# A change to a kernel

A Trainium2 kernel in Tile. Each change is traced through the code before it is run; then its result is given, and at the end why.

## The inputs

From the reference program:

~~~python
D_MODEL = 1024
BATCH = 1
SEQ = 512
DEPTH = 1
BLOCK = 128
EPS = 1e-6
MLA_HEADS = 8
MLA_NOPE = 64
MLA_ROPE = 32
MLA_V = 64
MLA_KV_RANK = 256
ROPE_THETA = 10000.0
DIL_PATTERNS = ((128, 1), (512, 4), (2048, 16))
N_DIL_GROUPS = 3
DIL_HEADS = 8
DIL_HEAD_DIM = 64
N_EXPERT_GROUPS = 4
EXPERTS_PER_GROUP = 8
N_EXPERTS = N_EXPERT_GROUPS * EXPERTS_PER_GROUP
TOP_K_EXPERT = 2
D_FF_EXPERT = 256
MLA_Q_COLS = MLA_HEADS * (MLA_NOPE + MLA_ROPE)
DIL_COLS = 3 * N_DIL_GROUPS * DIL_HEADS * DIL_HEAD_DIM
GATE_COLS = 2 * D_MODEL
IN_COLS = MLA_Q_COLS + MLA_KV_RANK + MLA_ROPE + DIL_COLS + GATE_COLS
DEPTH_2 = 2
HEAD_DIM = 64
MOBA_HEADS = 8
SB_HEADS = 8
MOBA_WIDTH = MOBA_HEADS * HEAD_DIM
SB_WIDTH = SB_HEADS * HEAD_DIM
ATTN_IN = 3 * (MOBA_WIDTH + SB_WIDTH)
ATTN_OUT = MOBA_WIDTH + SB_WIDTH
MOBA_BLOCK = 256
MOBA_TOPK = 3
MOBA_Q_CHUNK = 32
SB_Q_BLOCK = 128
ROPE_THETA_2 = 500000.0
ROPE_DIMS = HEAD_DIM // 4
GDN_HEADS = 8
GDN_HEAD_DIM = 128
GDN_CONV = 4
def setup_inputs(seed=0):
    out = dict(first_inputs(seed))
    for name, value in second_inputs(seed + 1).items():
        if name != "x":
            out[name + "_2"] = value
    return out
def setup_inputs(seed=0):
    import zlib
    import numpy as np
    out = dict(_drawn_inputs(seed))
    spreads = {}
    factors = {'norm_attn': 4.388,
     'b_gate': 8.0,
     'norm_ckv': 5.895,
     'q_norm_mla': 8.0,
     'k_norm_mla': 8.0,
     'q_norm_dil': 8.0,
     'k_norm_dil': 5.146,
     'b_router_group': 59.16,
     'b_router_expert': 21.522,
     'norm_mix_g_2': 3.19,
     'norm_ffn_g_2': 13.592,
     'gdn_norm_g_2': 26.694,
     'norm_ffn': 5.57}
    for name, (base, spread) in spreads.items():
        noise = np.random.default_rng([zlib.crc32(name.encode()), seed]).standard_normal(out[name].shape)
        drawn = base * np.exp(spread * noise) if base else spread * noise
        out[name] = jnp.asarray(drawn.astype(out[name].dtype))
    for name, factor in factors.items():
        out[name] = (out[name] * factor).astype(out[name].dtype)
    return out
~~~

## The kernel

This version passes the check below. Parts that the changes do not touch are left out, as marked.

~~~python
import math
from contextlib import ExitStack
from itertools import zip_longest
import numpy as np
import concourse.bass as bass
import concourse.tile as tile
from concourse import mybir
F32 = mybir.dt.float32
F32R = mybir.dt.float32r
BF = mybir.dt.bfloat16
I32 = mybir.dt.int32
AF = mybir.ActivationFunctionType
OP = mybir.AluOpType
# ... lines 14 to 18 left out
NT = 4
D = 1024
KD = 8
def shape_constants():
# ... lines 23 to 46 left out
    at = {}
# ... lines 48 to 55 left out
class Model:
    def __init__(self, tc, I, out):
        self.tc, self.nc, self.I, self.out = tc, tc.nc, I, out
        self.slots = 64
# ... lines 60 to 71 left out
    def ps(self, tag, name=None, bufs=None, dt=F32, shape=(128, 512)):
        return self.psum.tile(list(shape), dt, name=name or tag, tag=tag,
                              bufs=bufs or {"acc": 3, "s": 2, "t": 2, "o": 1}[tag])
# ... lines 75 to 80 left out
        raw = cut(self.wraw.tile([128, 1024], F32, name="wraw"))
# ... lines 82 to 107 left out
    def proj_tok(self, w, c0, ncols, nk, lhs, consume, tail=3, keep=0):
# ... lines 109 to 117 left out
            accs = {t: self.ps("acc" if t < 3 else "s", name=f"acc{t}") for t in range(NT)}
# ... lines 119 to 125 left out
                accs[t] = self.ps("acc", name="acc")
# ... lines 127 to 146 left out
    def rsqrt_mean(self, pool, ss, n, width, name):
        nc = self.nc
        ms = pool.tile([128, width], F32, name=name + "m")
        rs = pool.tile([128, width], F32, name=name + "r")
# ... lines 151 to 153 left out
    def norm_tile(self, pool, h, src, grow):
# ... lines 155 to 157 left out
        rs = self.rsqrt_mean(pool, ss, D, 1, "nt_")
        nc.vector.scalar_tensor_tensor(h, src, rs[:, :1], grow, op0=OP.mult, op1=OP.mult)
        return rs
    def norm_T(self, pool, t, src, A, B, dst, bufs=2):
# ... lines 162 to 167 left out
        rs = self.rsqrt_mean(self.small, ss, D, 1, "nt_")
# ... lines 169 to 214 left out
        nc.scalar.activation(c, r, AF.Sin, scale=-1.0, bias=self.halfpi[:, :1])
        return s, c
    def run(self, at):
        tc, nc, I = self.tc, self.nc, self.I
        self.at = at
        with ExitStack() as ctx:
            E = self.E = ctx.enter_context
            cp = self.cp = E(tc.tile_pool(name="const", bufs=1))
            self.wraw = E(tc.tile_pool(name="wraw", bufs=3))
            self.whl = E(tc.tile_pool(name="whl", bufs=4))
            self.small = E(tc.tile_pool(name="small", bufs=2))
# ... lines 226 to 229 left out
            self.hp = self.hctx.enter_context(tc.tile_pool(name="hT", bufs=1))
# ... lines 231 to 244 left out
            self.one = cp.tile([128, 1], F32, name="one")
# ... lines 246 to 306 left out
    def first_mix(self):
        tc, nc, I = self.tc, self.nc, self.I
# ... lines 309 to 312 left out
        right = dict(side="right", reuse_waits="tile")
        lhs = lambda k, t: (hh[:, k, t * 128:(t + 1) * 128], hl[:, k, t * 128:(t + 1) * 128])
        rhs = lambda k: (hh[:, k], hl[:, k])
        with ExitStack() as ctx:
            E = ctx.enter_context
            kp = E(tc.tile_pool(name="keep", bufs=1, **right))
            oA = (kp.tile([128, 4, T], F32R, name="oAh"), kp.tile([128, 4, T], F32R, name="oAl"))
            with tc.tile_pool(name="nrm", bufs=2, **right) as np_:
# ... lines 321 to 329 left out
            dp = left.enter_context(tc.tile_pool(name="dil", bufs=2, reuse_waits="tile"))
            dil = Dilated(self, ap, dp, w_in, H)
            with tc.tile_pool(name="soft", bufs=1, reuse_waits="tile") as sp:
# ... lines 333 to 336 left out
            with tc.tile_pool(name="dilq", bufs=1, **right) as qp:
# ... lines 338 to 356 left out
                    ps = self.ps("acc", name="gps")
# ... lines 358 to 365 left out
            with tc.tile_pool(name="dilr", bufs=1, **right) as rp:
                dil.combine(rp, oB)
            X = self.new_x()
# ... lines 369 to 371 left out
            mp = E(tc.tile_pool(name="merge", bufs=2, **right))
            M = self.new_h()
# ... lines 374 to 391 left out
        r = self.wraw.tile([128, 1024], F32, name="wraw")[:n, :128]
# ... lines 393 to 402 left out
        nc, I = self.nc, self.I
        m = self.wraw.tile([128, 1024], F32, name="wraw")[:, :I["masks"].shape[1]]
# ... lines 405 to 424 left out
        nc, I = self.nc, self.I
# ... lines 426 to 428 left out
            raw = self.wraw.tile([128, 1024], F32, name="wraw")
# ... lines 430 to 440 left out
                nc.tensor.matmul(p[32 * g:32 * g + 32, :256], self.cst("ones")[:, :32],
                                 self.acc_ada[:, g * 256:(g + 1) * 256], start=True, stop=True)
# ... lines 443 to 466 left out
    def ada_norm(self, pool, l, part, t, bufs=2):
# ... lines 468 to 471 left out
    def add_out(self, pool, w, nk, lhs, gate, after):
        nc, X = self.nc, self.X
        for c in range(2):
            sl = slice(c * 512, c * 512 + 512)
            def consume(t, ps):
# ... lines 477 to 482 left out
    def second_mix(self):
        tc, nc, I, X = self.tc, self.nc, self.I, self.X
        right = dict(side="right", reuse_waits="tile")
        w_in = I["attn_w_in_2"][0]
        with tc.tile_pool(name="nrm2", bufs=2, **right) as np_:
# ... lines 488 to 492 left out
        with ExitStack() as ctx:
            E = ctx.enter_context
# ... lines 495 to 503 left out
            mp = mctx.enter_context(tc.tile_pool(name="moba", bufs=1, **right))
            wp = mctx.enter_context(tc.tile_pool(name="mobaw", bufs=2, **right))
# ... lines 506 to 521 left out
            def roped(a, evict):
                def consume(t, ps):
# ... lines 524 to 548 left out
            def v_proj(a):
                V = self.new_v(ap)
                def consume(t, ps):
# ... lines 552 to 554 left out
            V = v_proj(2)
# ... lines 556 to 569 left out
                    ps = self.ps("acc", name="sps")
# ... lines 571 to 582 left out
            V = v_proj(5)
# ... lines 584 to 609 left out
            tp = E(tc.tile_pool(name="attn", bufs=2, reuse_waits="tile"))
# ... lines 611 to 617 left out
    def stick_pair(self, ap, sp, q, k, V, p, oB):
        nc = self.nc
        banks = [[(0, 0)], [(1, 0)], [(0, 1), (0, 3)], [(1, 1), (1, 3)], [(0, 2), (1, 2)]]
        Z, at = [], {}
        for b, jobs in enumerate(banks):
            z = self.ps(("acc", "s", "acc", "s", "acc")[b], name="Z")
# ... lines 624 to 658 left out
        for b, jobs in enumerate(banks):
            for s, j in jobs:
                _, o, n = at[s, j]
# ... lines 662 to 676 left out
    def ffn(self, l, after):
        tc, nc, I = self.tc, self.nc, self.I
        right = dict(side="right", reuse_waits="tile")
# ... lines 680 to 683 left out
        with tc.tile_pool(name="hid", bufs=1, **right) as hp, tc.tile_pool(name="hidw", bufs=2, **right) as wp:
# ... lines 685 to 687 left out
            for f in range(NF):
# ... lines 689 to 695 left out
                for j in range(2):
# ... lines 697 to 702 left out
                    self.proj_feat(u, KD, rhs, p)
                    ps.append(p)
                s = wp.tile([128, T], F32, name="ao")
# ... lines 706 to 709 left out
            self.add_out(wp, I["ffn_w_out_2"][l], NF,
# ... lines 711 to 713 left out
    def gdn(self):
        tc, nc, I = self.tc, self.nc, self.I
        right = dict(side="right", reuse_waits="tile")
# ... lines 717 to 719 left out
        NH, C = 8, 128
        xd = self.dram.tile([128, NT, D], F32, name="xd")
        nc.sync.dma_start(xd, self.X)
        self.xctx.close()
        rowd = self.dram.tile([2, NH, T], F32, name="rowd")
        with ExitStack() as ctx:
            E = ctx.enter_context
            mp = E(tc.tile_pool(name="gmain", bufs=1, **right))
            tile_ = lambda nm: mp.tile([128, NH, T], F32, name=nm)
            K, Q, V, X = (tile_(n) for n in ("gk", "gq", "gv", "gx"))
            sp = E(tc.tile_pool(name="gsmall", bufs=1, **right))
            lp = E(tc.tile_pool(name="glev", bufs=1, **right))
# ... lines 732 to 746 left out
            raw = self.wraw.tile([128, 1024], F32, name="wraw")[:, :128].rearrange("p (k n) -> p k n", k=KD)
            nc.sync.dma_start(raw, w_in[:, 4096:4112].rearrange("(k p) n -> p k n", p=128))
            uh = self.whl.tile([128, 1024], F32R, name="whi")[:, :128].rearrange("p (k n) -> p k n", k=KD)
            ul = self.whl.tile([128, 1024], F32R, name="wlo")[:, :128].rearrange("p (k n) -> p k n", k=KD)
# ... lines 751 to 753 left out
            for h in range(3):
                u = self.unit(w_in[:, (8 + h) * 128:(9 + h) * 128].rearrange("(k p) n -> p k n", p=128), KD, 128)
                first.append((u, self.ps("acc", name="gps")))
            self.feat_start(first + [((uh, ul), gab[:16])], KD, rhs)
# ... lines 758 to 764 left out
            def decay():
# ... lines 766 to 771 left out
                nc.vector.tensor_tensor(xs[:, :, :8], pv[:, :, :8], dtb[:, None, :].to_broadcast([128, NT, 8]), op=OP.add)
                nc.vector.tensor_scalar(xs[:, :, 8:], pv[:, :, 8:], -1.0, None, op0=OP.mult)
                nc.scalar.activation(sf, xs, AF.Abs)
                nc.scalar.activation(sf, sf, AF.Exp, scale=-1.0)
                nc.scalar.activation(sf, sf, AF.Ln, bias=self.one[:, :1])
                nc.vector.scalar_tensor_tensor(sf, xs, 0.0, sf, op0=OP.max, op1=OP.add)
                nc.scalar.activation(beta, lbeta, AF.Exp, scale=-1.0)
                g = small("gg")
                nc.vector.scalar_tensor_tensor(g, sf[:, :, :8], -1.0, ea[:, None, :].to_broadcast([128, NT, 8]),
# ... lines 781 to 783 left out
                nc.tensor.matmul(ps[:, 32:64], self.cst("ones"), flat(g), start=True, stop=True)
# ... lines 785 to 795 left out
            def proj(f, consume):
                if f in first:
                    return consume(first[f])
                u = self.unit(w_in[:, f * 128:(f + 1) * 128].rearrange("(k p) n -> p k n", p=128), KD, 128)
                ps = self.ps("acc", name="gps")
                self.proj_feat(u, KD, rhs, ps)
                consume(ps)
            def conved(f, dst):
                def consume(ps):
                    y = cw.tile([128, T], F32, name="gy")
                    w = lambda i: conv[:, i * 24 + f:i * 24 + f + 1]
                    nc.scalar.activation(y, ps, AF.Copy, scale=w(3))
# ... lines 808 to 811 left out
                proj(f, consume)
            def with_norms(f0, dst, extra, between=None):
                SS = self.ps("o", name="gss")
                sqs = []
                for h in range(NH):
# ... lines 817 to 819 left out
                    sqs.append(sq)
# ... lines 821 to 841 left out
            def expo(e, col):
                self.masked = nc.gpsimd.tensor_tensor(e, e, mask[:, None, :].to_broadcast([128, 4, C]), op=OP.add)
# ... lines 844 to 883 left out
            def substitute(count):
                for j in steps[:count]:
                    n = 32 - j
                    tv = V[:, 4, j % 2 * 256:][:, :j * n].rearrange("p (i m) -> p i m", i=j)
                    nc.vector.tensor_tensor(tv, U[:, :j, j:j + 1].to_broadcast([128, j, n]),
                                            W[:, j:j + 1, j:].to_broadcast([128, j, n]), op=OP.mult)
                    nc.vector.tensor_tensor(W[:, :j, j:], W[:, :j, j:], tv, op=OP.subtract)
                del steps[:count]
            Xv = X.rearrange("p h (n c) -> p h n c", n=NT)
            with tc.issue_after(self.masked.ins):
                nc.gpsimd.memset(X, 0.0)
# ... lines 895 to 904 left out
            def between(h):
# ... lines 906 to 908 left out
                elif h < 6:
# ... lines 910 to 924 left out
            def merge(h):
# ... lines 926 to 933 left out
                nc.scalar.activation(u, v4(p), AF.Copy)
# ... lines 935 to 947 left out
                nc.scalar.activation(u[hi, :, lo], p[hi, :, lo], AF.Copy)
# ... lines 949 to 953 left out
            def merges(*heads):
                for _ in zip_longest(*(merge(h) for h in heads)):
# ... lines 956 to 958 left out
            for i, h in enumerate(order):
# ... lines 960 to 964 left out
                nc.scalar.activation(V[:, h], p, AF.Copy)
# ... lines 966 to 972 left out
            Z = BT
            def gate(h):
                def consume(ps):
# ... lines 976 to 978 left out
                proj(24 + h, consume)
            rp = E(tc.tile_pool(name="grec", bufs=2, **right))
            S = E(tc.tile_pool(name="gS", bufs=1, **right)).tile([128, NH, C], F32, name="gS")
            h4 = lambda p: p.rearrange("p (h c) -> p h c", h=4)
            def chunk(n, h0):
                ch = slice(n * C, (n + 1) * C)
                hs = range(h0, h0 + 4)
                e = rp.tile([128, 4, C], F32, name="gea2")
                nc.gpsimd.dma_start(e, drow(1, h0, n * C, [[T, 4], [1, C]]))
                expo(e, lambda i: col[:, n, h0 + i:h0 + i + 1])
                KQ = self.ps("acc", name="gKQ")
                for i, h in enumerate(hs):
                    nc.tensor.matmul(h4(KQ)[:, i], K[:, h, ch], Q[:, h, ch], start=True, stop=True)
                at = rp.tile([128, 4, C], F32, name="gat")
                nc.vector.tensor_tensor(at, h4(KQ), e, op=OP.mult)
                if n:
                    KS = self.ps("s", name="gKS")
                    r = rp.tile([128, 4, C], F32, name="gr")
# ... lines 997 to 1004 left out
                vn = rp.tile([128, 4, C], F32, name="gvn")
                nc.vector.tensor_tensor(vn, h4(VN), beta[:, n, h0:h0 + 4, None].to_broadcast([128, 4, C]), op=OP.mult)
                if n < NT - 1:
# ... lines 1008 to 1010 left out
                    kt = rp.tile([128, 4, C], F32, name="gkt")
                    nc.vector.tensor_tensor(kt, h4(p), kd[:, n, h0:h0 + 4, None].to_broadcast([128, 4, C]), op=OP.mult)
# ... lines 1013 to 1017 left out
                if n:
                    for i, h in enumerate(hs):
                        nc.scalar.activation(o[:, i], h4(QS)[:, i], AF.Copy, scale=eq[:, n, h:h + 1])
                if n < NT - 1:
                    SU = self.ps("acc", name="gSU")
# ... lines 1023 to 1030 left out
                AV = self.ps("acc", name="gAV")
                for i, h in enumerate(hs):
                    nc.tensor.matmul(h4(AV)[:, i], at[:, i], vn[:, i], start=True, stop=True)
                if n:
                    nc.vector.tensor_tensor(o, o, h4(AV), op=OP.add)
                else:
                    nc.scalar.activation(o, h4(AV), AF.Copy)
            def level(n, h0):
                o = Vv[:, h0:h0 + 4, n]
                sq = rp.tile([128, 4, C], F32, name="gr")
                nc.scalar.activation(sq, o, AF.Square)
                ss = rp.tile([128, 4], F32, name="goss")
                nc.vector.tensor_reduce(ss, sq, axis=AX.X, op=OP.add)
                rs = self.rsqrt_mean(rp, ss, C, 4, "go")
                nc.gpsimd.tensor_tensor(o, o, rs[:, :, None].to_broadcast([128, 4, C]), op=OP.mult)
# ... lines 1046 to 1080 left out
            M = self.new_h()
# ... lines 1082 to 1091 left out
        X = self.new_x(side="right")
        hctx = ExitStack()
        self.hp = hctx.enter_context(tc.tile_pool(name="hT2", bufs=1, **right))
        for t in range(NT):
            nc.sync.dma_start(X[:, t], xd[:, t])
        with tc.tile_pool(name="gout", bufs=1, **right) as op_:
            row = self.mod_row(op_, 1, 2, "gate")
            self.add_out(op_, I["gdn_w_out_2"][0], KD,
# ... lines 1100 to 1103 left out
    def new_x(self, **where):
        self.xctx = ExitStack()
        self.X = self.xctx.enter_context(
            self.tc.tile_pool(name="X", bufs=1, reuse_waits="tile", **where)).tile([128, NT, D], F32, name="X")
        return self.X
    def finish(self, pool, t):
        nc, I = self.nc, self.I
        if t == 0:
            self.fin = [x.bitcast(F32).rearrange("p k n -> p (k n)") for x in self.new_h()]
            self.fg = self.bcast_row(self.adap, I["final_norm_g_2"], D, "adaacc")
        h = self.fin[t // 2][:, t % 2 * D:(t % 2 + 1) * D]
        halves = [slice(c * 512, c * 512 + 512) for c in range(2)]
        ss = [self.small.tile([128, 1], F32, name="nt_s") for c in range(2)]
        for c, sl in enumerate(halves):
            nc.scalar.activation(h[:, sl], self.X[:, t, sl], AF.Square, accum_out=ss[c])
        s = self.small.tile([128, 1], F32, name="nss")
        nc.gpsimd.tensor_tensor(s, ss[0], ss[1], op=OP.add)
        rs = self.rsqrt_mean(self.small, s, D, 1, "nt_")
        for sl in halves:
            nc.vector.scalar_tensor_tensor(h[:, sl], self.X[:, t, sl], rs[:, :1], self.fg[:, sl], op0=OP.mult, op1=OP.mult)
            nc.sync.dma_start(self.out[0, t * 128:(t + 1) * 128, sl], h[:, sl])
    def moe(self):
        tc, nc, I, X = self.tc, self.nc, self.I, self.X
        right = dict(side="right", reuse_waits="tile")
        SL = self.slots
        NP, NR = 16, 8
        NS = 13
        self.ada_rate = 0
        M = self.M
        h2d = self.dram.tile([T, D], F32, name="h2d")
        with ExitStack() as ctx:
            E = ctx.enter_context
# ... lines 1136 to 1141 stand in the diff
            fetched = {}
            slots = {8: [rawp.tile([128, 2, 1024], F32, name="eraw") for z in range(NR)],
# ... lines 1144 to 1150 stand in the diff
            queue += [(t, 0, "y") for t in range(NT)]
            size = lambda u: 8 if u[0] in "gy" else 4
            def load(raw, e, u, n):
                part = lambda nm: e(nm).rearrange("(p k) n -> p (k n)", p=128)[:, u:u + n]
                if len(raw.shape) > 2:
                    for j, nm in enumerate(("w_gate", "w_up")):
                        nc.sync.dma_start(raw[:, j], part(nm))
                    return raw.rearrange("p j (k n) -> p k j n", n=256)
                nc.sync.dma_start(raw, part("w_down"))
                return raw.rearrange("p (c n) -> p c n", c=2)
            def gather(x, at):
                nc.gpsimd.indirect_dma_start(
                    out=x, out_offset=None, in_=h2d, in_offset=bass.IndirectOffsetOnAxis(ap=at, axis=0),
                    bounds_check=T - 1, oob_is_err=False)
                return x
            def fetch():
                for job in list(queue):
                    q, i, u = job
                    free = slots[size(u)]
                    if u == "y":
                        free = [r for r in free if not any(r is x for x in kept)]
                    if not free or u == "x" and not routed or u == "y" and len(sent) < NS:
                        continue
                    queue.remove(job)
                    raw = free[0]
                    slots[size(u)] = [r for r in slots[size(u)] if r is not raw]
                    if u == "y":
                        for j in range(2):
                            r = (j * NT + q) * 128
                            nc.sync.dma_start(raw[:, j], self.yd[r:r + 128, :])
                        got = raw
                    elif u == "x":
                        got = gather(raw, gidx[:, q:q + 1])
                    else:
# ... lines 1185 to 1190 stand in the diff
                    return [fetched[q, i, f"d{u - 4}"][1] for i in range(2)]
# ... lines 1192 to 1198 stand in the diff
                fetch()
            grow = self.bcast_row(one, I["norm_ffn"][0], D, "mgrow")
            wr = one.tile([128, KD, 36], F32, name="wr")
            nc.gpsimd.dma_start(wr[:, :, :4], I["w_router_group"][0].rearrange("(k p) n -> p k n", p=128))
            nc.gpsimd.dma_start(wr[:, :, 4:], I["w_router_expert"][0].rearrange("(k p) n -> p k n", p=128))
            gc = self.col(one, I["norm_ffn"][0], 128, KD, "gc")
            nc.vector.tensor_tensor(wr, wr, gc[:, :, None].to_broadcast([128, KD, 36]), op=OP.mult)
            br = one.tile([128, 36], F32, name="br")
            for dst, a in ((br[:, :4], I["b_router_group"][0]), (br[:, 4:], I["b_router_expert"][0])):
                nc.gpsimd.dma_start(dst, bass.AP(tensor=a.tensor, offset=a.offset, ap=[[0, 128], [1, a.shape[0]]]))
            iota, tok = self.cst("iota"), self.cst("tok")
            lg = one.tile([128, NT, 4 + 4 + 32], F32, name="lg")
            nc.vector.memset(lg[:, :, :4], -3e38)
            gm = one.tile([128, NT, 8], F32, name="gm")
            ex = one.tile([128, NT, 8], F32, name="ex")
            oh = kp.tile([128, NT, 2, 32], F32, name="ohe")
            both = one.tile([128, NT, 32], F32, name="both")
# ... lines 1216 to 1221 stand in the diff
                if SL < 64:
                    nc.vector.memset(at, 0.0)
                if w:
                    rw = pool.tile([128, 1], F32, name="rw", bufs=3)
                    nc.vector.tensor_scalar(rw, r, float(-w * SL), None, op0=OP.add)
                    r = rw
                nc.vector.tensor_scalar(at[:, :SL], iota[:, :SL], r, val, op0=OP.is_equal, op1=OP.mult)
                return at
            def gather_rows(pool, w, t, ps, val):
                for j in range(2):
                    at = slot_row(pool, w, t, j, val(j))
# ... lines 1233 to 1238 stand in the diff
                nc.gpsimd.dma_start(h2d[t * 128:(t + 1) * 128, :], h)
                def rest():
                    hT = rp.tile([128, KD, 128], F32, name="h2T")
                    for half in range(2):
                        p = self.ps("t", name="h2p")
                        for k in range(4):
                            c = (half * 4 + k) * 128
                            nc.tensor.transpose(p[:, k * 128:(k + 1) * 128], X[:, t, c:c + 128], self.ident)
                        pv = p.rearrange("p (k n) -> p k n", k=4)
                        if half:
                            nc.scalar.activation(hT[:, 4:], pv, AF.Copy)
# ... lines 1250 to 1252 left out
                    for k in range(KD):
                        nc.tensor.matmul(ps[:, :36], hT[:, k], wr[:, k], start=k == 0, stop=k == KD - 1)
                    pr = rps[:, 32 * t:32 * t + 32]
                    if t:
                        nc.tensor.matmul(pr, self.cst("ones"), pre[:, t - 1], start=True, stop=False)
                    tile_ = lambda n, shape, dt=F32: rp.tile([128] + shape, dt, name=n)
                    nc.vector.scalar_tensor_tensor(lg[:, t, 4:], ps[:, :36], rs[:, :1], br, op0=OP.mult, op1=OP.add)
# ... lines 1260 to 1265 left out
                    nc.vector.tensor_scalar(out, iota[:, 4:8], gif[:, :1], -3e38, op0=OP.not_equal, op1=OP.mult)
                    em = tile_("em", [4, 8])
                    nc.vector.tensor_tensor(em, lg[:, t, 8:].rearrange("p (g i) -> p g i", g=4),
                                            out[:, :, None].to_broadcast([128, 4, 8]), op=OP.add)
# ... lines 1270 to 1272 left out
                    nc.vector.max_index(ei, ex[:, t], em)
                    eif = tile_("eif", [2])
                    nc.vector.tensor_copy(eif, ei[:, :2])
                    nc.vector.tensor_tensor(oh[:, t], iota[:, None, :32].to_broadcast([128, 2, 32]),
                                            eif[:, :, None].to_broadcast([128, 2, 32]), op=OP.is_equal)
                    nc.vector.tensor_tensor(both[:, t], oh[:, t, 0], oh[:, t, 1], op=OP.add)
                    if t:
                        nc.vector.tensor_tensor(pre[:, t], pre[:, t - 1], both[:, t], op=OP.add)
# ... lines 1281 to 1286 stand in the diff
                    gather_rows(rp, 0, t, tps[:, :16], lambda j: tok[:, t + NT * j:t + NT * j + 1])
                return rest
            for c in range(2):
                sl = slice(c * 512, c * 512 + 512)
                def consume(t, ps):
                    nc.vector.tensor_tensor(X[:, t, sl], X[:, t, sl], ps, op=OP.add)
                    if c and t == 0:
                        fetch()
                    return route(t) if c else None
                self.proj_tok(I["w_out"][0], c * 512, 512, KD,
                              lambda k, t: (M[0][:, k, t * 128:(t + 1) * 128], M[1][:, k, t * 128:(t + 1) * 128]), consume)
            kept += [v[:, 2 * i:2 * i + 2] for v in (self.hp.tile([128, 4, 1024], F32, name=n) for n in ("hhi", "hlo"))
                     for i in range(2)]
            slots[8] += kept
            slots[4] += [self.whl.tile([128, 1024], F32, name=n) for i in range(4) for n in ("whi", "wlo")]
            fetch()
            self.flush()
            def tokens(ps, gidx, gf, to=None):
                nc.vector.tensor_scalar(gf, ps, 0.0, 1e6, op0=OP.is_equal, op1=OP.mult)
                nc.vector.scalar_tensor_tensor(gf, ps, -1.0, gf, op0=OP.add, op1=OP.add)
                if to is not None:
                    nc.vector.tensor_copy(to, gf)
                    second = one.tile([128, 16], F32, name="second")
# ... lines 1310 to 1318 left out
            nc.tensor.matmul(total, self.cst("ones"), pre[:, NT - 1], start=True, stop=True)
            most = kp.tile([128, 1], F32, name="most")
            nc.vector.reduce_max(most, total, axis=AX.X)
            mosti = kp.tile([128, 1], I32, name="mosti")
            nc.vector.tensor_copy(mosti, most)
            ng = one.tile([128, NT, 1], F32, name="ng")
            nc.vector.tensor_scalar(ng, gm[:, :, :1], -1.0, None, op0=OP.mult)
            gs = one.tile([128, NT], F32, name="gs")
            ge = one.tile([128, NT, 4], F32, name="ge")
            for t in range(NT):
                nc.scalar.activation(ge[:, t], lg[:, t, 4:8], AF.Exp, bias=ng[:, t, :], accum_out=gs[:, t:t + 1])
            e2 = one.tile([128, NT], F32, name="e2")
            nc.vector.tensor_tensor(e2, ex[:, :, 1], ex[:, :, 0], op=OP.subtract)
            nc.scalar.activation(e2, e2, AF.Exp)
            dn = one.tile([128, NT], F32, name="dn")
# ... lines 1334 to 1336 left out
            nc.vector.tensor_tensor(cw[:, 1], cw[:, 0], e2, op=OP.mult)
            tp.close()
            wp = E(tc.tile_pool(name="moew", bufs=2, **right))
            bp = E(tc.tile_pool(name="moeb", bufs=1, **right))
            span = bp.tile([128, T], F32, name="span")
            def pair(get, then, gf_, wg_, to_=None):
                if to_ is None:
                    oh = wp.tile([128, T], F32R, name="oh", bufs=1)
# ... lines 1345 to 1352 stand in the diff
                    pv = p.rearrange("p (k n) -> p k n", k=4)
                    if half:
                        nc.vector.tensor_copy(xT[:, 4:], pv)
                    else:
                        nc.scalar.activation(xT[:, :4], pv, AF.Copy)
                then("x")
                yield
                def products(out, a, k, us, kk, start, stop):
# ... lines 1361 to 1363 left out
                ps = self.ps("acc", name="eps_")
                for u in range(4):
                    us = get(u)
                    for kk in range(2):
                        k = 2 * u + kk
                        products(ps, xT, k, us, kk, k == 0, k == KD - 1)
# ... lines 1370 to 1372 left out
                sg = wp.tile([128, 256], F32, name="sg", bufs=1)
# ... lines 1374 to 1379 left out
                eT = wp.tile([128, 2, 128], F32, name="eT", bufs=1)
                nc.scalar.activation(eT, p[:, :256].rearrange("p (k n) -> p k n", k=2), AF.Copy)
# ... lines 1382 to 1389 left out
                if to_ is not None:
                    y = wp.tile([128, D], F32, name="y")
                    nc.scalar.activation(y[:, :512], py[0], AF.Copy, scale=wg_)
                    nc.vector.tensor_scalar(y[:, 512:], py[1], wg_, None, op0=OP.mult)
                    nc.gpsimd.indirect_dma_start(
                        out=self.yd, out_offset=bass.IndirectOffsetOnAxis(ap=to_, axis=0), in_=y, in_offset=None,
                        bounds_check=2 * T - 1, oob_is_err=False)
                    sent.append(True)
                    return
                yh = wp.tile([128, 2, 512], F32R, name="yh", bufs=1)
                yl = wp.tile([128, 2, 512], F32R, name="yl", bufs=1)
                for c in range(2):
                    nc.scalar.activation(yh[:, c], py[c], AF.Copy, scale=wg_)
# ... lines 1403 to 1405 left out
                for t in range(NT):
                    for c in range(2):
                        ps = self.ps("acc", name="cps")
# ... lines 1409 to 1411 left out
                        nc.vector.tensor_tensor(X[:, t, sl], X[:, t, sl], ps, op=OP.add)
# ... lines 1413 to 1415 left out
            for t in range(NT):
                nc.vector.tensor_scalar(span[:, t * 128:t * 128 + 128], iota, 128.0 * t, None, op0=OP.add)
            with tc.If(cnt > SL):
                with tc.tile_pool(name="ovf", bufs=1, side="right") as fp:
                    for w in range(1, T // SL):
                        tabs = [fp.tile([128, 16], dt, name=n) for n, dt in (("fg", I32), ("fs", F32), ("fw", F32))]
# ... lines 1422 to 1428 left out
                        with tc.For_i(0, NP) as q:
# ... lines 1430 to 1432 left out
                            raw = lambda: self.wraw.tile([128, 1024], F32, name="wraw")
# ... lines 1434 to 1437 left out
                                load(raw(), w(i), 1024 * (u - 4), 1024) for i in range(2)]
                            for _ in pair(get, lambda u: None, *cols[1:]):
                                pass
            nc.scalar.activation(most, most, AF.Silu)
            for t in range(NT):
                gather_rows(bp, 0, t, tps[:, 16:32], weight(t))
            nc.vector.tensor_copy(wgt, tps[:, 16:32])
            before, now = iter(()), None
# ... lines 1446 to 1453 stand in the diff
                                  *(v[:, q:q + 1] for v in (gf, wgt, dest)[:3 if q < NS else 2]))
            for q in range(NP + 1):
                now = now or make(q)
                if q == 0:
                    go(now), go(now)
                after = make(q + 1) if q < NP - 1 else iter(())
                for g in (after, now, before, now, before, now, before, now, after, before, before, before):
                    go(g)
                before, now = now, after
                if q == NP - 1:
                    for t in range(NT):
                        y = take(t, "y")
                        for j in range(2):
                            nc.vector.tensor_tensor(X[:, t], X[:, t], y[:, j], op=OP.add)
                        done(t, "y")
    def mla(self, ap, sp, w_in, lhs, oA, right, dil):
        tc, nc, I = self.tc, self.nc, self.I
        with tc.tile_pool(name="mla", bufs=1, **right) as mp, tc.tile_pool(name="mlaw", bufs=2, **right) as wp, \
                tc.tile_pool(name="more", bufs=1, **right) as self.more:
            gkv = self.bcast_row(mp, I["norm_ckv"][0], 256, "gkv")
            zero = self.adap.tile([128, D], F32, name="adaacc")
            nc.gpsimd.memset(zero, 0.0)
            self.yd = self.dram.tile([2 * T, D], F32, name="yd")
# ... lines 1477 to 1480 left out
            def ckv_consume(t, ps):
                junk = wp.tile([128, 4, 96], F32, name="qsq").rearrange("p h d -> p (h d)")[:, :256]
                ss = wp.tile([128, 1], F32, name="css")
                nc.scalar.activation(junk, ps[:, :256], AF.Square, accum_out=ss)
                nc.scalar.activation(kr[:, t], ps[:, 256:288], AF.Copy)
                nc.scalar.activation(junk[:, :32], kr[:, t], AF.Square, accum_out=krs[:, t:t + 1])
                rs = self.rsqrt_mean(wp, ss, 256, 1, "c")
                cn = wp.tile([128, 4, 96], F32, name="qx").rearrange("p h d -> p (h d)")[:, :256]
                nc.vector.scalar_tensor_tensor(cn, ps[:, :256], rs[:, :1], gkv, op0=OP.mult, op1=OP.mult)
# ... lines 1490 to 1497 left out
            self.proj_tok(w_in, 768, 288, KD, lhs, ckv_consume, keep=1)
# ... lines 1499 to 1510 left out
            for nm in ("q", "k"):
                g = self.bcast_row(mp, I[nm + "_norm_mla"][0], 96, "g" + nm)
                rope[nm] = tabs = [mp.tile([128, NT, 32], F32, name=f"rt{nm}{i}") for i in range(2)]
                for tb, src in zip(tabs, (cs, sn)):
                    for z in range(2):
                        lo = 64 + 16 * z
                        nc.vector.tensor_tensor(tb[:, :, 16 * z:16 * z + 16], src,
                                                g[:, None, lo:lo + 16].to_broadcast([128, NT, 16]), op=OP.mult)
# ... lines 1519 to 1524 left out
            V = self.new_v(ap)
            def heads_T(x, nh, h0, t, dst, gc):
# ... lines 1527 to 1529 left out
                nc.scalar.activation(dst[:, h0:h0 + nh, t * 128:(t + 1) * 128],
                                     p[:96].rearrange("p (h n) -> p h n", h=nh), AF.Copy, scale=gc[:, :1])
            def q_chunk(c, qT):
                def consume(t, ps):
                    x = wp.tile([128, 4, 96], F32, name="qx")
                    v = ps[:, :384].rearrange("p (h d) -> p h d", h=4)
                    nc.scalar.activation(x, v, AF.Copy)
                    sq = wp.tile([128, 4, 96], F32, name="qsq")
                    nc.scalar.activation(sq, x, AF.Square)
                    ss = wp.tile([128, 4], F32, name="qss")
                    nc.vector.tensor_reduce(ss, sq, axis=AX.X, op=OP.add)
                    rs = self.rsqrt_mean(wp, ss, 96, 4, "q")
                    nc.vector.tensor_tensor(x, x, rs[:, :, None].to_broadcast([128, 4, 96]), op=OP.mult)
                    self.rope_tok(nc.gpsimd, wp, x[:, :, 64:], *(r[:, t, None, :].to_broadcast([128, 4, 32]) for r in rope["q"]))
                    return lambda: heads_T(x, 4, 0, t, qT, gcol["q"])
                self.proj_tok(w_in, 384 * c, 384, KD, lhs, consume, keep=1)
            def kv_chunk(c, kT):
                def consume(t, ps):
                    v = ps.rearrange("p (h d) -> p h d", h=4)
                    nc.scalar.activation(V[:, t, 4 * c:4 * c + 4], v[:, :, 64:], AF.Copy)
                    x = wp.tile([128, 4, 96], F32, name="qx")
                    nc.scalar.activation(x[:, :, :64], v[:, :, :64], AF.Copy)
                    sq = wp.tile([128, 4, 96], F32, name="qsq")
                    nc.scalar.activation(sq[:, :, :64], x[:, :, :64], AF.Square)
                    ss = wp.tile([128, 4], F32, name="qss")
                    nc.vector.tensor_reduce(ss, sq[:, :, :64], axis=AX.X, op=OP.add)
                    nc.vector.tensor_scalar(ss, ss, krs[:, t:t + 1], None, op0=OP.add)
                    rs = self.rsqrt_mean(wp, ss, 96, 4, "q")
                    nc.vector.tensor_tensor(x[:, :, :64], x[:, :, :64], rs[:, :, None].to_broadcast([128, 4, 64]), op=OP.mult)
                    nc.vector.tensor_tensor(x[:, :, 64:], kr[:, t, None, :].to_broadcast([128, 4, 32]),
                                            rs[:, :, None].to_broadcast([128, 4, 32]), op=OP.mult)
                    return lambda: heads_T(x, 4, 0, t, kT, gcol["k"])
                clhs = lambda k, t: (cT[0][:, k, t * 128:(t + 1) * 128], cT[1][:, k, t * 128:(t + 1) * 128])
                self.proj_tok(I["w_ukv"][0], 512 * c, 512, 2, clhs, consume, keep=1)
# ... lines 1564 to 1584 left out
class Dilated:
    def __init__(self, M, ap, dp, w_in, H):
        self.M, self.ap, self.dp, self.w_in, self.H = M, ap, dp, w_in, H
        nc, cp, I = M.nc, M.cp, M.I
        self.qT, self.kT, self.V = {}, {}, {}
    def load_gains(self):
        nc, I = self.M.nc, self.M.I
# ... lines 1592 to 1598 left out
        M, nc = self.M, self.M.nc
# ... lines 1600 to 1611 left out
    def normed(self, g, a, evict):
        M, nc, dp = self.M, self.M.nc, self.dp
        def consume(t, ps):
# ... lines 1615 to 1618 left out
            nc.vector.tensor_reduce(ss, sq, axis=AX.X, op=OP.add)
            rs = M.rsqrt_mean(dp, ss, 64, 8, "d")
            x = dp.tile([128, 8, 64], F32, name="dx")
            nc.vector.tensor_tensor(x, v, rs[:, :, None].to_broadcast([128, 8, 64]), op=OP.mult)
# ... lines 1623 to 1629 left out
        M.proj_tok(self.w_in, 1056 + (a * 3 + g) * 512, 512, KD, self.lhs(g), consume, keep=1)
    def q(self, g, pool):
# ... lines 1632 to 1637 left out
        def evict(t, p):
            sl = slice(t * 128, t * 128 + 128)
            nc.scalar.activation(q[:64, :, 0, sl], p[:64], AF.Copy, scale=self.gains[:64, 0, g:g + 1])
            nc.vector.tensor_scalar(q[64:, :, 1, sl], p[64:], self.gains[64:, 0, g:g + 1], None, op0=OP.mult)
        self.normed(g, 0, evict)
    def k(self, g):
        nc = self.M.nc
        k = self.kT[g] = self.dp.tile([128, 4, T], F32, name="dk", bufs=1)
        def evict(t, p):
            nc.scalar.activation(k[:, :, t * 128:t * 128 + 128], p, AF.Copy, scale=self.gains[:, 1, g:g + 1])
        self.normed(g, 1, evict)
    def v(self, g):
        M, nc = self.M, self.M.nc
        V = self.V[g] = M.new_v(self.ap)
        def consume(t, ps):
            nc.scalar.activation(V[:, t].rearrange("p h d -> p (h d)"), ps, AF.Copy)
        M.proj_tok(self.w_in, 1056 + (6 + g) * 512, 512, KD, self.lhs(g), consume)
# ... lines 1655 to 1660 left out
    def pair(self, g, p):
        M, nc, dp, ap = self.M, self.M.nc, self.dp, self.ap
# ... lines 1663 to 1668 left out
        for job in jobs:
# ... lines 1670 to 1680 left out
            nc.vector.reduce_max(mx[:, :nj], Sv, axis=AX.X)
# ... lines 1682 to 1695 left out
            for j, (s, i) in enumerate(job):
                for b in range(n // 128):
                    z = len(blocks)
                    nc.tensor.transpose(PT[:, z * 128:(z + 1) * 128], Pv[:, j, b * 128:(b + 1) * 128], M.ident)
                    blocks.append((s, i, i - (n // 128 - 1) + b))
# ... lines 1701 to 1711 left out
    def combine(self, bp, oB):
        M, nc = self.M, self.M.nc
# ... lines 1714 to 1721 left out
        nc.vector.tensor_tensor(w, m, mx[:, None].to_broadcast([128, 3, NT, 8]), op=OP.subtract)
# ... lines 1723 to 1729 left out
        nc.vector.tensor_tensor(w, w, z[:, None].to_broadcast([128, 3, NT, 8]), op=OP.mult)
        oT = self.oT
        for p in range(4):
            for g in range(3):
                r = bp.tile([128, NT, 2, 64], F32, name="drep", bufs=3)
                src = w[:, g, :, 2 * p:2 * p + 2, None].to_broadcast([128, NT, 2, 64])
                if g % 2:
                    nc.vector.tensor_copy(r, src)
                else:
                    nc.scalar.activation(r, src, AF.Copy)
# ... lines 1740 to 1746 left out
_INS = ["x", "positions", "norm_attn", "w_in", "b_gate", "norm_ckv", "w_ukv", "q_norm_mla", "k_norm_mla",
        "q_norm_dil", "k_norm_dil", "w_o_mla", "w_o_dil", "w_out", "norm_ffn", "w_router_group",
# ... lines 1749 to 1752 left out
def kernel(**inputs):
    import concourse.bacc as bacc
    from concourse.bass_utils import run_bass_kernel_spmd
    consts, at = shape_constants()
    nc = bacc.Bacc("TRN2", target_bir_lowering=False, num_devices=1)
    arrays, I = {}, {}
    for name in _INS + list(consts):
        a = np.ascontiguousarray(consts[name] if name in consts else inputs[name])
        arrays[f"in_{name}_dram"] = a
        I[name] = nc.dram_tensor(f"in_{name}_dram", a.shape, mybir.dt.from_np(a.dtype), kind="ExternalInput").ap()
    out = nc.dram_tensor("out_0_dram", (1, T, D), F32, kind="ExternalOutput").ap()
    with tile.TileContext(nc) as tc:
        Model(tc, I, out).run(at)
    r = run_bass_kernel_spmd(nc, [arrays], core_ids=[0])
    return r.results[0]["out_0_dram"]
~~~

## The check

Each version is built for the chip and then run in the instruction-level simulator with its race detector on. The run must end, and the outputs must be finite and agree with the reference within bounds. A version can fail by a data race, a semaphore race, a deadlock, NaN or inf, wrong values, a read of memory that it has not written, or a refusal by the build. The simulator fills memory that was never written with NaN and refuses most reads of bytes that still belong to an earlier tile. Tile gives a tile its slot at its first write; tiles of one tag take their slots in the order in which the code first writes them, while other ready work may be reordered; a deadlock over slots is found when the kernel is built.

## Change 1, to the kernel above

~~~diff
--- before.py
+++ after.py
@@ -1136,6 +1136,7 @@
             kp = E(tc.tile_pool(name="moek", bufs=1, **right))
             rawp = E(tc.tile_pool(name="moeraw", bufs=NR, **right))
             one4 = E(tc.tile_pool(name="moerow", bufs=1, **right))
+            xp = E(tc.tile_pool(name="moex", bufs=2, **right))
             tp = ExitStack()
             rp = tp.enter_context(tc.tile_pool(name="rout", bufs=2, **right))
             one = tp.enter_context(tc.tile_pool(name="rout1", bufs=1, **right))
@@ -1144,7 +1145,7 @@
                      4: [one4.tile([128, 1024], F32, name="erow")]}
             queue, kept, routed, sent = [], [], [], []
             for q in range(NP + 1):
-                if 2 < q < NP - 1:
+                if 3 < q < NP - 1:
                     queue.append((q + 1, 0, "x"))
                 queue += [(q - z, i, u) for z, u in ((0, "g0"), (1, "d0"), (0, "g1"), (1, "d1"))
                           for i in range(2) if 0 <= q - z < NP]
@@ -1185,6 +1186,8 @@
                         got = load(raw, lambda nm: I[nm][0][2 * q + i], 1024 * int(u[1]), 1024)
                     fetched[q, i, u] = raw, got
             def take(q, u):
+                if (q, u) == (0, "x"):
+                    return None
                 if u in ("x", "y"):
                     return fetched[q, 0, u][1]
                 if u > 3:
@@ -1192,7 +1195,7 @@
                 r = u % 2 * 2
                 return [fetched[q, i, f"g{u // 2}"][1][:, r:r + 2] for i in range(2)]
             def done(q, u):
-                if u in (0, 2):
+                if u in (0, 2) or (q, u) == (0, "x"):
                     return
                 name = {1: "g0", 3: "g1", 4: "d0", 5: "d1"}.get(u, u)
                 slots[size(name)] += [fetched.pop((q, i, name))[0] for i in range(1 if name in ("x", "y") else 2)]
@@ -1216,6 +1219,10 @@
             pre = one.tile([128, NT, 32], F32, name="pre")
             rank = kp.tile([128, NT, 2], F32, name="rank")
             rps, tps = self.ps("o", name="rps"), self.ps("s", name="tps")
+            gk = one.tile([128, KD], F32, name="gk")
+            nc.gpsimd.dma_start(gk, I["norm_ffn"][0].rearrange("(p k) -> p k", k=KD))
+            xT0 = xp.tile([128, KD, 128], F32, name="xT")
+            x0, placed = [], []
             def slot_row(pool, w, t, j, val):
                 at = pool.tile([128, 64], F32, name="at", bufs=3)
                 r = rank[:, t, j:j + 1]
@@ -1233,6 +1240,32 @@
                     e = oh[:, t, j].rearrange("p (q i) -> p i q", i=2)
                     for i in range(2):
                         nc.tensor.matmul(ps[64 * i:64 * i + 64], at, e[:, i], start=j + t == 0, stop=j + t == NT)
+            def first_tokens(t, rs, pr):
+                w = rp.tile([128, 2], F32, name="fw")
+                nc.vector.tensor_scalar(w, both[:, t, :2], rs[:, :1], None, op0=OP.mult)
+                at = rp.tile([128, 2], F32, name="fr")
+                nc.vector.tensor_copy(at, pr[:, :2])
+                ones = rp.tile([128, 2, 64], F32, name="fo")
+                if SL < 64:
+                    nc.vector.memset(ones, 0.0)
+                for i in range(2):
+                    nc.vector.tensor_scalar(ones[:, i, :SL], iota[:, :SL], at[:, i:i + 1], w[:, i:i + 1],
+                                            op0=OP.is_equal, op1=OP.mult)
+                placed.append(ones.rearrange("p i s -> p (i s)"))
+                if t == 0:
+                    return
+                if t == 1:
+                    x0.extend(self.ps("acc", name="xp0") for half in range(2))
+                for z in range(0 if t == 1 else t, t + 1):
+                    for k in range(KD):
+                        nc.tensor.matmul(x0[k // 4][:, k % 4 * 128:k % 4 * 128 + 128], X[:, z, k::8], placed[z],
+                                         start=z == 0, stop=z == NT - 1)
+                if t < NT - 1:
+                    return
+                for k in range(4):
+                    nc.scalar.activation(xT0[:, k], x0[0][:, k * 128:k * 128 + 128], AF.Copy, scale=gk[:, k:k + 1])
+                nc.vector.tensor_tensor(xT0[:, 4:], x0[1].rearrange("p (k n) -> p k n", k=4),
+                                        gk[:, 4:, None].to_broadcast([128, 4, 128]), op=OP.mult)
             def route(t):
                 h = rp.tile([128, D], F32, name="nh")
                 rs = self.norm_tile(rp, h, X[:, t], grow)
@@ -1281,6 +1314,7 @@
                     else:
                         nc.vector.tensor_copy(pre[:, 0], both[:, 0])
                     nc.tensor.matmul(pr, self.cst("below"), both[:, t], start=t == 0, stop=True)
+                    first_tokens(t, rs, pr)
                     rm = tile_("rm", [2, 32])
                     nc.vector.tensor_tensor(rm, oh[:, t], pr[:, None, :].to_broadcast([128, 2, 32]), op=OP.mult)
                     nc.vector.tensor_reduce(rank[:, t], rm, axis=AX.X, op=OP.add)
@@ -1345,8 +1379,8 @@
                     nc.gpsimd.tensor_scalar(oh, span, gf_, None, op0=OP.is_equal)
                 yield
                 x = get("x")
-                xT = wp.tile([128, KD, 128], F32, name="xT")
-                for half in range(2):
+                xT = xT0 if x is None else xp.tile([128, KD, 128], F32, name="xT")
+                for half in range(0 if x is None else 2):
                     p = self.ps("t", name="xp")
                     for k in range(4):
                         nc.tensor.transpose(p[:, k * 128:k * 128 + 128], x[:, half * 4 + k::8], self.ident)
@@ -1446,8 +1480,8 @@
             go = lambda g: next(g, None)
             xg = bp.tile([128, 1024], F32, name="xg")
             nc.gpsimd.memset(xg, 0.0)
-            slots[4] += [self.wraw.tile([128, 1024], F32, name="wraw") for _ in range(3)] + [xg]
-            queue[:0] = [(q, 0, "x") for q in range(4)]
+            slots[4] += [xg] + [self.wraw.tile([128, 1024], F32, name="wraw") for _ in range(3)]
+            queue[:0] = [(q, 0, "x") for q in range(1, 5)]
             routed.append(True)
             fetch()
             make = lambda q: pair(lambda u: take(q, u), lambda u: done(q, u),
~~~

### Trace

1. Hunks in order.
   - Pool `moex` (`xp`, 2 bufs, right side), opened before `rout`.
   - Gather jobs: `3 < q < NP - 1` replaces `2 < q`.
   - `take`/`done`: special case for `(0, "x")`.
   - New `gk` [128, 8] in `one`, `xT0` [128, 8, 128] from `xp`, lists `x0` and `placed`.
   - `first_tokens`: `rp` tiles `fw`, `fr`, `fo`; two PSUM tiles of tag `acc`; matmuls from `X` and `placed`; evacuation into `xT0`.
   - Call of `first_tokens` after the `below` matmul.
   - `pair`: `xT` from `xp`, or `xT0` without transposes.
   - `slots[4]` puts `xg` first; initial gathers are `range(1, 5)`.

2. Space. `xp` holds 2 x 4 KiB, which were `wp`'s `xT` slots, so the expert phase keeps its total. The routing phase gains 8 KiB, plus about 1 KiB for `fo` and a few dozen bytes. The pools it precedes there (`rout`, `rout1`) close at `tp.close()`, after which `moew` and `moeb` hold `y` (8 KiB), `yh`, `yl` (8 KiB), `span`, `xg`, `oh` and more. The full total cannot be formed because tiles of the routing pools are left out; nothing printed shows the routing phase overtaking the later one.

3. Job list. Before: q = 3..14 appended x for 4..15, and the front held 0..3. After: q = 4..14 appends 5..15, and the front holds 1..4. Pairs 1..15 each appear once, and pair 0 needs none. `take(0, "x")` returns `None` before touching `fetched`, and `done(0, "x")` returns before `fetched.pop`. No KeyError follows.

4. Slots of the first gathers. x1 goes to `xg`, which `nc.gpsimd.memset(xg, 0.0)` has written; x2..x4 go to the three `wraw` tiles. Before, x0..x2 went to the `wraw` tiles and x3 to `xg`. Could x4 in a `wraw` tile read unwritten rows, since the gather skips out-of-range indices? The index preparation at 1310 to 1318 is left out, so an out-of-range row cannot be ruled in or out for pair 4. The kind of access is unchanged: a fresh `wraw` tile filled by one indirect DMA. No failure is shown by the printed lines.

5. `xp` slots. `xT0` is first written in `rest(3)` and takes one slot until pair 0's products. The overflow block's `pair` calls and pair 1 use the other slot; pair 2 then waits for `xT0`'s release. Pair 0's readers do not depend on pair 2's writes, so no cycle appears.

6. `acc` slots. `x0` takes two of three `acc` banks from `rest(1)` to `rest(3)`. Can the third bank serve everything between? Projection accumulators for chunk c = 1 are consumed per t, each freed by the add into `X[:, t, sl]`. The logits tile's allocation is left out at 1250 to 1252; if its tag is `acc`, it is one bank, freed by the `scalar_tensor_tensor` into `lg`. One free bank is enough for one such tile at a time. The body of `proj_tok` is left out, so its exact interleaving is unseen; a deadlock is not shown.

7. Operands of `first_tokens`. `both[:, t]` is written just before the call. `rs` comes from `norm_tile`, and is the [128, 1] scalar used in the same `rest`. `pr` is read from PSUM by VectorE alone, after the closing `below` matmul. In the `ones` instruction the input is `iota` and the two pointer scalars are both F32, as the Trainium skill's VectorE scalar rule asks. `X[:, z, k::8]` is [128 tokens, 128 features] in SBUF and `placed[z]` is [128, 128]; both are F32. The output is [128, 128] in one bank. The ScalarE copy and VectorE multiply read one PSUM tensor each and write SBUF. All legal.

8. Lifetimes of `fo`. With two bufs, `placed[0]` is read in `rest(1)` along with `placed[1]`; `fo` for t = 2 reuses slot 0 after that. `X[:, z]` is complete when `route(z)` is called, because c = 1 has been added for that t, and expert sums come later. Both close.

9. Meaning. `xT` in the old path takes transposes of `x[:, half * 4 + k::8]`, so partition p of slice k is feature 8p + k. The new product gives the same feature on partition p, slot `64 * i + rank` in the columns, with `rs` inside the weight and `gk[p, k]` = norm_ffn[8p + k] on evacuation. `half` 0 covers k = 0..3 and `half` 1 covers k = 4..7. The intended sum over z = 0..3 is right.

10. Does the accumulation actually sum? The lines are
   `for z in range(0 if t == 1 else t, t + 1):`
   `for k in range(KD):`
   `start=z == 0, stop=z == NT - 1`, with output `x0[k // 4][:, k % 4 * 128:k % 4 * 128 + 128]`.
   Each F32 tile of [128, 512] is a whole 2 KiB bank, so four column groups share a bank and all four quadrants. The loop has z outside and k inside, so all four groups are open at once. The Trainium skill's PSUM page states that a starting matmul clears the written bits of the whole bank over the quadrants it writes, not merely its own columns, leaving the data.

11. By hand, t = 1, z = 0, bank `x0[0]`.
   - k = 0, start: all bits cleared, columns 0..127 written and their bits set.
   - k = 1, start: all bits cleared again, so columns 0..127 lose theirs; columns 128..255 written and set.
   - k = 2, start: only columns 256..383 remain set.
   - k = 3, start: only columns 384..511 remain set.
   Bank `x0[1]` goes the same way for k = 4..7.

12. t = 1, z = 1, no start. k = 0 finds columns 0..127 clear and overwrites: the z = 0 product is lost, and the bits are set. k = 1 and k = 2 do likewise. k = 3 finds its bits set and adds. In the other bank k = 4, 5, 6 overwrite and k = 7 adds. At z = 2 (t = 2) and z = 3 (t = 3) every bit is set, so all add. The result lacks token block 0 for six of the eight feature slices.

13. Is something else protecting these groups? Tile gives two TensorE instructions on one bank of one tile queue order, and TensorE runs its matmuls in that order, so no schedule puts z = 1, k = 0 ahead of the later starts in its bank. No memset precedes, and a start flag is used. The neighbouring code differs: `gather_rows` uses `start=j + t == 0`, one start per bank and quadrant pair (`ps[64 * i:64 * i + 64]` are distinct quadrants), and each `pr` group in `rps` closes before the next opens. The suspicion stands.

14. Consequence. Tokens 0..127 routed to expert 0 or 1 and ranked below `SL` get a column of `xT0` that is zero except features 8p + 3 and 8p + 7. Slots of unplaced tokens are unaffected, and every number is finite, since overwriting stores a real product. Those tokens' two projections, the activation and the down projection are then computed from a quarter of their features, weighted and sent to the residual. Only if none of the first 128 tokens chooses experts 0 or 1 would the output be unharmed; with 256 choices over 32 experts, about 16 are expected there if balanced, though the router biases are enlarged.

15. Weighing. The certain fault on every schedule is step 12: interleaved starting groups in one bank lose the first token block. The slot, space and gather questions showed no failure. Forecast: the run ends with finite but wrong values; the remaining chance is a routing that sends no early token to the first two experts, or a discrepancy below the bounds.

Verdict before the run: it gives wrong values (chance of passing: 7 in 100).

### Result

The version deadlocked.

~~~text
DeadlockException: Deadlock detected!
Tile xT_6331 (needed by I-6199, BassTileConditionalBlock from kernel.py::1452) is waiting for a slot of tag 'xT' (without tag= or offset=, a tile's tag is its name) of pool 'moex' (bufs=2); only 1 of that tag's slots is held (by xT_5526), but this control-flow block can't start until as many are free as its body uses.
If the tiles on a line above must be live at the same time, raise bufs= for their tag or give some of them another tag.
  line 1798, in kernel: with tile.TileContext(nc) as tc:
~~~

## Trying a fix

The message says that a conditional block needs `xT_6331` from `moex` (bufs=2), where `xT_5526` holds one slot, and cannot start until the slots its body uses are free. `xT0` is written in `rest(3)` and read by pair 0's products, traced after the `tc.If(cnt > SL)` block. That body calls `pair` once per `w`, and its `xT` tiles rotate over both slots. Moving `xT` beside the long-lived `xT0` in `xp` set this off; step 5 counted single slots. The body needs an `xT` outside `moex`. `yh` is idle there until the products are done and equally large, so no space is added, unlike bufs=3. Step 12's lost sums are a separate fault: only each bank's first matmul may start.

~~~diff
--- before.py
+++ after.py
@@ -1260,5 +1260,5 @@
                     for k in range(KD):
                         nc.tensor.matmul(x0[k // 4][:, k % 4 * 128:k % 4 * 128 + 128], X[:, z, k::8], placed[z],
-                                         start=z == 0, stop=z == NT - 1)
+                                         start=z == 0 and k % 4 == 0, stop=z == NT - 1 and k % 4 == 3)
                 if t < NT - 1:
                     return
@@ -1374,5 +1374,5 @@
             bp = E(tc.tile_pool(name="moeb", bufs=1, **right))
             span = bp.tile([128, T], F32, name="span")
-            def pair(get, then, gf_, wg_, to_=None):
+            def pair(get, then, gf_, wg_, to_=None, new=lambda: xp.tile([128, KD, 128], F32, name="xT")):
                 if to_ is None:
                     oh = wp.tile([128, T], F32R, name="oh", bufs=1)
@@ -1380,5 +1380,5 @@
                 yield
                 x = get("x")
-                xT = xT0 if x is None else xp.tile([128, KD, 128], F32, name="xT")
+                xT = xT0 if x is None else new()
                 for half in range(0 if x is None else 2):
                     p = self.ps("t", name="xp")
@@ -1471,5 +1471,6 @@
                                 load(raw().rearrange("p (j n) -> p j n", j=2), w(i), 512 * u, 512) if u < 4 else
                                 load(raw(), w(i), 1024 * (u - 4), 1024) for i in range(2)]
-                            for _ in pair(get, lambda u: None, *cols[1:]):
+                            for _ in pair(get, lambda u: None, *cols[1:],
+                                          new=lambda: wp.tile([128, KD, 128], F32, name="yh", bufs=1)):
                                 pass
             nc.scalar.activation(most, most, AF.Silu)
~~~

The block no longer asks for a `moex` slot, and no `yh` tile is live before it. Inside the body, `yh` follows the last read of `xT`, so its one slot can rotate. With one start per bank, the other columns find clear bits, overwrite at z = 0 and add afterwards. Space is unchanged. The remaining risks are a later slot conflict in left-out lines or an unforeseen numeric difference; both look smaller than the faults removed. Chance of passing: 80 in 100.

The patched version passed the check.

The run confirms the four edits together for the check, not on a chip; no run tested the `start` and `stop` line alone. The patch cures the fault: the block's body takes no `moex` slot. In the block `xT` and `yh` now share one slot. That `yh` follows the last read of `xT` rests partly on left-out lines, and nothing printed shows whether the run entered the block. A third `xp` slot, 4 KiB more, was not tried: the body's `xT` tiles may rotate over three slots as they do over two, and the block would then need all three.

## Why change 1 failed

The deciding rule comes from the message: the block starts only when as many slots are free as its body uses. Pair 0 cannot go first to free `xT0`: its `eps_` tile has tag `acc`, as the block's have, and tiles of one tag are first written in code order. Before the change `xT` was a `wp` tile, first used inside the block, so nothing held its slots there.

On a chip. The build stops while the instructions are being ordered, so no program exists and nothing reaches a chip.

The trace in hindsight. Step 5 went wrong: "The overflow block's `pair` calls and pair 1 use the other slot". It treated the block's `xT` tiles as taken one at a time, without checking that the block is scheduled as one unit and that `xT0`'s last reader stands after it. Its "no cycle appears" looked only at pair 2.

Steps 10 to 12 found a separate fault, which was not run, since the build stopped first. By the written-bits rule their arithmetic holds: six of eight slices lose token block 0.

In step 15, "The slot, space and gather questions showed no failure" rests on step 5. The forecast that the run ends falls with it, because a slot deadlock stops the build before any value exists. Step 6's open question about `acc` is answered by the patched version, which keeps `x0` in those banks and passes.

To carry over. When a tile is first written before a control-flow block and last read after it, count that tag's slots less the held one against all that the block's body uses as one unit, and check whether the last reader can be ordered ahead of the block.
